# A change to a kernel

A Trainium2 kernel in raw Bass. Each change is traced through the code before it is run; then its result is given, and at the end why.

## The inputs

From the reference program:

~~~python
D_MODEL = 1024
BATCH = 1
SEQ = 1024
DEPTH = 1
DEC_BATCH = 8
DEC_SEQ = 8
PAST_LEN = 2048
PAGE_SIZE = 128
HEAD_DIM = 64
MIX_WIDTH = D_MODEL
ATT_HEADS = MIX_WIDTH // (2 * HEAD_DIM)
ATT_KV_HEADS = ATT_HEADS // 4
ATT_GROUP = ATT_HEADS // ATT_KV_HEADS
WINDOW = 128
ATT_BLOCK = WINDOW
ATT_Q = ATT_HEADS * HEAD_DIM
ATT_KV = ATT_KV_HEADS * HEAD_DIM
DN_HEADS = 8
DN_DK = HEAD_DIM
DN_DV = HEAD_DIM
DN_WIDTH = DN_HEADS * DN_DV
DN_QKV = 2 * DN_HEADS * DN_DK + DN_WIDTH
CONV_W = 4
DN_CHUNK = 64
IN_WIDTH = ATT_Q + 2 * ATT_KV + DN_QKV + DN_WIDTH + 2 * DN_HEADS
N_KEYS = 128
N_EXPERTS = N_KEYS * N_KEYS
PEER_HEADS = 8
PEER_QDIM = 256
PEER_TOPK = 16
PEER_BLOCK = 256
PLE_DIM = 256
EPS = 1e-6
kernel_name = 'hymba_swa_gdn_peer_step'
~~~

The reference program's inputs, by name, type and shape:

~~~text
x_prompt: float32 [1, 1024, 1024]
x_sample: float32 [8, 8, 1024]
p_prompt: float32 [1, 1, 1024, 256]
p_sample: float32 [1, 8, 8, 256]
cache_swa_k: float32 [1, 8, 128, 2, 64]
cache_swa_v: float32 [1, 8, 128, 2, 64]
state_conv: float32 [1, 8, 3, 1536]
state_delta: float32 [1, 8, 8, 64, 64]
norm_mix: float32 [1, 1024]
w_in: float32 [1, 1024, 2832]
conv_w: float32 [1, 4, 1536]
attn_sinks: float32 [1, 8]
dn_a_log: float32 [1, 8]
dn_dt_bias: float32 [1, 8]
dn_norm: float32 [1, 64]
w_out: float32 [1, 1024, 1024]
norm_ffn: float32 [1, 1024]
peer_wq: float32 [1, 1024, 2048]
peer_keys1: float32 [1, 8, 128, 128]
peer_keys2: float32 [1, 8, 128, 128]
peer_u: float32 [1, 16384, 1024]
peer_v: float32 [1, 16384, 1024]
norm_ple: float32 [1, 1024]
ple_in: float32 [1, 256, 1024]
ple_gate: float32 [1, 1024, 1024]
norm_final: float32 [1024]
~~~

## The kernel

This version passes the check below. Parts that the changes do not touch are left out, as marked.

~~~python
import concourse.bass as bass
from concourse import mybir
from contextlib import ExitStack
F32 = mybir.dt.float32
I32 = mybir.dt.int32
U32 = mybir.dt.uint32
ALU = mybir.AluOpType
ACT = mybir.ActivationFunctionType
AXX = mybir.AxisListType.X
P = 128
D = 1024
KD = D // P
SEQ = 1024
TILES = SEQ // P
DB, DS = 8, 8
NS = DB * DS
# ... lines 17 to 40 left out
def mixer_block(nc, sems, a, out, h_rows):
    with ExitStack() as ctx:
# ... lines 43 to 46 left out
        bank = [ctx.enter_context(nc.psum_tensor(f"mbank{b}", [P, 512], F32)) for b in range(8)]
        w_in = sb("w_in_sb", [P, KD, INW])
        w_flat = w_in[:, :, :].rearrange("p k n -> p (k n)")
        w_out = sb("w_out_sb", [P, KD, D])
        ident = sb("m_ident", [P, P])
        tri = sb("m_tri", [P, P])
        tri8 = sb("m_tri8", [P, NS])
        level = sb("m_level", [P, len(LEVELS), P])
        ones = sb("m_ones", [P, P])
        same8 = sb("m_same8", [P, NS])
        seq_of = sb("m_seq_of", [P, DB])
        pair_diag = sb("m_pair_diag", [P, P])
        g_mix = sb("g_mix_sb", [P, KD])
# ... lines 60 to 70 left out
        xh = sb("x_and_h", [P, D])
        x = xn = h = xh
        st = sb("m_stats", [P, 4])
        aT = sb("aT_sb", [P, KD, P])
        attT = sb("att_T", [P, 4, P])
# ... lines 76 to 80 left out
        kv = sb("kv_sb", [P, 2, P])
# ... lines 82 to 95 left out
        x_res = rT[:, 0:2, :, :].rearrange("p a c t -> p (a c t)")
# ... lines 97 to 107 left out
        bt = pT_flat[:, 0:1024].rearrange("p (h t) -> p h t", h=DH)
        t1 = pT_flat[:, 1024:2048].rearrange("p (h t) -> p h t", h=DH)
# ... lines 110 to 116 stand in the diff
        def over(n):
            at[0] += n
            assert at[0] <= KD * INW
            return w_flat[:, at[0] - n:at[0]]
        s2s = over(DB * PAIRS * P).rearrange("p (b c v) -> p b c v", b=DB, c=PAIRS)
        kgm = over(DB * PAIRS * NS).rearrange("p (b c t) -> p b c t", b=DB, c=PAIRS)
        qgm = over(DB * PAIRS * NS).rearrange("p (b c t) -> p b c t", b=DB, c=PAIRS)
# ... lines 124 to 135 left out
        names = ("const_in w_dn_in w_in_in w_out_in misc_in consts x_in rms xn_ready xT_ps aT_ready dqkv_ps "
                 "cin_ready kv_ps kv_sb q_ps q_sb z_ps z_sb silu_done conv_done rows_ps sq_done ssq_done rn_sqrt "
                 "soft_in soft_out gate_ready gsum_ps e_in exp_ready drow_ready rT_ps rT_a rT_v gram_ps "
                 "kgs_ps y0_ready b_ready t_ps t_sb zz_ps xx_ready y1_ps y1_sb ty_ps ty_sb yz_ps vn_ready "
                 "o_ps upd_ps osq_done ossq orms dn_ready dnT_ps dnT_sb score_ps sc_ready nm_ready "
                 "prob_done probs_ready pT_ps pT_sb att_ps att_sb proj_ps h_ready h_out sp_passed "
                 "state_out stc_in stc_ps stc_sb cache_in state_in vnew_in kcT_ps kcT_sb over_clear "
                 "ktm_ready supd_ps supd_done conv_ps conv_sb crow_out out_done mm_masked sexp sprobs "
                 "xres_in").split()
# ... lines 145 to 147 left out
        def _(sp):
            sp.dma_start(x[:, :], a["x_prompt"][0, 0:P, :]).then_inc(s["x_in"], 16)
            wv = a["w_in"][0].rearrange("(k p) n -> p k n", p=P)
            for k in range(KD):
# ... lines 152 to 159 left out
            wo = a["w_out"][0]
            for b in range(GRP):
                for g in range(KVH):
                    r = (g * GRP + b) * HD
                    sp.dma_start(w_out[g * HD:(g + 1) * HD, b, :], wo[r:r + HD, :]).then_inc(s["w_out_in"], 16)
            sp.dma_start(w_out[:, 4:8, :], wo[512:1024, :].rearrange("(k p) n -> p k n", p=P)).then_inc(s["w_out_in"], 16)
            def tile(i):
                sp.wait_ge(s["gram_ps"], i + 1)
                sp.sem_inc(s["sp_passed"], 1)
                sp.dma_start(x_res[:, :], a["x_prompt"][0, bass.ds(i * P, P), :]).then_inc(s["xres_in"], 16)
            def store(i):
# ... lines 171 to 188 stand in the diff
                q, c = divmod(hh, 2)
                sp.dma_start(out["s_p"][0, 0, hh], s2[c * HD:(c + 1) * HD, q, c * HD:(c + 1) * HD]).then_inc(s["state_out"], 16)
            sp.dma_start(x[0:NS, :], a["x_sample"].rearrange("b t d -> (b t) d")).then_inc(s["x_in"], 16)
# ... lines 192 to 204 left out
            sp.wait_ge(s["kv_sb"], TILES + 1)
# ... lines 206 to 212 left out
            sp.dma_start(x_res[0:NS, :], a["x_sample"].rearrange("b t d -> (b t) d")).then_inc(s["xres_in"], 16)
            sp.wait_ge(s["supd_done"], DB)
            for b in range(DB):
                for hh in range(DH):
                    q, c = divmod(hh, 2)
# ... lines 218 to 224 stand in the diff
        @block.gpsimd
        def _(pool):
# ... lines 227 to 229 left out
            g.memset(ident[:, :], 0.0)
# ... lines 231 to 234 left out
            g.affine_select(out=ident[:, :], in_=ident[:, :], compare_op=ALU.not_equal, fill=1.0,
                            base=0, pattern=[[-1, P]], channel_multiplier=1)
            pool.drain()
            pool.sem_inc(s["consts"], 1)
# ... lines 239 to 275 left out
            g.tensor_tensor(tri8[:, :], tri[:, 0:NS], same8[:, :], ALU.mult)
# ... lines 277 to 287 left out
            g.tensor_copy(dist_old[:, :], dist[:, 0:WIN])
            pool.drain()
# ... lines 290 to 296 stand in the diff
            g.memset(qgm[:, :, :, :], 0.0)
            pool.drain()
            pool.sem_inc(s["over_clear"], 1)
        @block.tensor
        def _(pe):
            t = nc.tensor
            pe.wait_ge(s["consts"], 1)
            def x_T(i, r):
                pe.wait_ge(s["xn_ready"], i + 1)
                for k in range(KD):
                    m = t.transpose(bank[6 + k // 4][:, (k % 4) * P:(k % 4) * P + r], xn[0:r, k * P:(k + 1) * P], ident[0:r, 0:r])
                m.then_inc(s["xT_ps"], 1)
            def dqkv(i, r, blocks):
                for n in blocks:
# ... lines 311 to 316 left out
                    for k in range(KD):
                        m = t.matmul(bank[6 + b % 2][:, c * P:c * P + r], w_in[:, k, w:w + P], aT[:, k, 0:r],
                                     start=(k == 0), stop=(k == KD - 1))
                    if c == 3:
                        m.then_inc(s["dqkv_ps"], 1)
            def queries(i, r, blocks):
                for c in blocks:
                    for k in range(KD):
                        m = t.matmul(bank[2][:, c * P:c * P + r], w_in[:, k, c * P:(c + 1) * P], aT[:, k, 0:r],
                                     start=(k == 0), stop=(k == KD - 1))
                    if c == GRP - 1:
                        m.then_inc(s["q_ps"], 1)
            def keys_values(i, r):
                for k in range(KD):
                    t.matmul(bank[3][0:r, 384:400], aT[:, k, 0:r], w_in[:, k, C_AB:INW],
                             start=(k == 0), stop=(k == KD - 1))
                for k in range(KD):
                    t.matmul(bank[3][0:r, 0:256], aT[:, k, 0:r], w_in[:, k, C_K:C_DN],
                             start=(k == 0), stop=(k == KD - 1))
                for k in range(KD):
                    m = t.matmul(bank[3][:, 256:256 + r], w_in[:, k, C_K:C_K + P], aT[:, k, 0:r],
                                 start=(k == 0), stop=(k == KD - 1))
                m.then_inc(s["kv_ps"], 1)
            def z_rows(i, r):
                pe.wait_ge(s["cin_ready"], 3 * i + 2)
                for k in range(KD):
                    m = t.matmul(bank[7][0:r, :], aT[:, k, 0:r], w_in[:, k, C_Z:C_AB],
                                 start=(k == 0), stop=(k == KD - 1))
                m.then_inc(s["z_ps"], 1)
            def front(i):
                x_T(i, P)
                pe.wait_ge(s["w_dn_in"], 16 * KD)
# ... lines 349 to 353 left out
            def front_sampled(i, r):
# ... lines 355 to 357 left out
                for n, b in enumerate((0, 1, 4)):
                    for k in range(KD):
                        m = t.matmul(bank[b][0:r, :], aT[:, k, 0:r], w_in[:, k, C_DN + n * 512:C_DN + (n + 1) * 512],
                                     start=(k == 0), stop=(k == KD - 1))
# ... lines 362 to 365 left out
                for c in range(CB):
                    if c == 8:
                        pe.wait_ge(s["cin_ready"], 3 * i + 1)
                    m = t.transpose(bank[6 + c // 4 % 2][:, (c % 4) * P:(c % 4) * P + r], crow[0:r, c * P:(c + 1) * P], ident[0:r, 0:r])
# ... lines 370 to 376 stand in the diff
                    for hh in range(AH):
                        g, p = divmod(hh, GRP)
# ... lines 379 to 381 left out
                else:
                    pe.wait_ge(s["stc_in"], 16)
                    for c in range(CB):
                        m = t.transpose(bank[3][:, c * 24:(c + 1) * 24], stconv[:, c * P:(c + 1) * P], ident[0:24, 0:24])
# ... lines 386 to 388 left out
                for c in range(CB):
                    m = t.transpose(bank[4 + c // 4][0:r, (c % 4) * P:(c % 4 + 1) * P], cs[:, c, 0:r], ident[:, :])
# ... lines 391 to 403 left out
                for hh in range(DH):
# ... lines 405 to 410 stand in the diff
                    for hh in range(AH):
                        for b in range(2):
                            m = t.transpose(bank[hh // 2][:, ((hh % 2) * 2 + b) * P:((hh % 2) * 2 + b + 1) * P],
                                            sc[:, hh, b * P:(b + 1) * P], ident[:, :])
                    m.then_inc(s["pT_ps"], 1)
                pe.wait_ge(s["drow_ready"], i + 1)
                for n, b in ((1, 4), (2, 5), (0, 6), (3, 7)):
                    for c in range(4):
                        m = t.transpose(bank[b][:, c * P:c * P + r], rows[0:r, n, c * P:(c + 1) * P], ident[0:r, 0:r])
# ... lines 420 to 422 left out
                for c in range(4):
                    m = t.transpose(bank[0][:, c * P:c * P + r], rows[0:r, 4, c * P:(c + 1) * P], ident[0:r, 0:r])
# ... lines 425 to 451 left out
                m.then_inc(s["kgs_ps"], 1)
# ... lines 453 to 459 stand in the diff
                    pe.wait_ge(s["b_ready"], NB * i + n + 1)
                    if n:
                        pe.wait_ge(s["xx_ready"], NX * i + n)
                    for hh in range(DH):
                        rhs = xx[0:r, hh, 0, 0:r] if n else ident[0:r, 0:r]
# ... lines 465 to 467 left out
                    if ahead and n == 1:
                        pe.wait_ge(s["y0_ready"], i + 1)
                        x_T(i + 1, P)
                    if ahead and n in gaps:
                        dqkv(i + 1, P, gaps[n][1])
# ... lines 473 to 486 left out
                if ahead:
                    pe.wait_ge(s["cin_ready"], 3 * i + 6)
                heads(6, lambda hh: xx[0:r, hh, 1, 0:r], y0, s["y1_ps"])
                if ahead:
                    queries(i + 1, P, (0,))
                if not sampled:
# ... lines 493 to 495 left out
                    if ahead:
# ... lines 497 to 499 left out
                    if ahead:
# ... lines 501 to 526 left out
                                     vn[0:r, c * P:(c + 1) * P], start=True, stop=True)
                    m.then_inc(s["upd_ps"], 1)
# ... lines 529 to 548 stand in the diff
                    m = t.transpose(bank[1 + b // 4][:, (b % 4) * P:(b % 4 + 1) * P], kc[:, b, :], ident[:, :])
                m.then_inc(s["kcT_ps"], 1)
# ... lines 551 to 561 left out
                for n in range(2 * DB):
                    t.transpose(bank[1][:, n * 32:(n + 1) * 32], ssc[0:32, n, 0:WIN], ident[0:32, 0:32])
                    m = t.transpose(bank[2][0:DS, n * 32:(n + 1) * 32], ssc[0:32, n, WIN:SKEYS], ident[0:32, 0:32])
# ... lines 565 to 574 left out
                pe.wait_ge(s["att_sb"], TILES + 1)
            NB = len(LEVELS)
# ... lines 577 to 592 stand in the diff
            row = lambda ap, n: ap.rearrange("(o n) -> o n", o=1).to_broadcast([P, n])
            act.dma_start(sinks[:, :], row(a["attn_sinks"][0], AH)).then_inc(s["const_in"], 16)
# ... lines 595 to 612 left out
            def x_rms(i, r):
                act.wait_ge(s["x_in"], 16 * (i + 1))
# ... lines 615 to 617 left out
            def conv_in(i, r, sampled, b):
                act.wait_ge(s["dqkv_ps"], 3 * i + b + 1)
                if sampled:
                    src = bank[6 + b % 2][:, :].rearrange("p (c t) -> p c t", c=4)[:, :, 0:r].rearrange("p c (q t) -> p c q t", t=DS)
                    for c in range(4):
                        dst = cin[:, b * 4 + c, 0:DB * 11].rearrange("p (q t) -> p q t", t=11)[:, :, 3:11]
                        m = ac.activation(dst, src[:, c], ACT.Copy)
                else:
                    m = ac.activation(cin[:, b * 4:b * 4 + 4, 3:3 + P],
                                      bank[6 + b % 2][:, :].rearrange("p (c t) -> p c t", c=4), ACT.Copy)
                m.then_inc(s["cin_ready"], 1)
            def queries(i, r, sampled):
                act.wait_ge(s["q_ps"], i + 1)
                if sampled:
                    for p in range(GRP):
                        m = ac.activation(qT_s[:, :, p, :], bank[2][:, p * P:p * P + NS].rearrange("p (b t) -> p b t", b=DB), ACT.Copy, scale=HD ** -0.5)
                else:
                    m = ac.activation(qT[:, :, 0:r], bank[2][:, :].rearrange("p (c t) -> p c t", c=GRP)[:, :, 0:r], ACT.Copy, scale=HD ** -0.5)
                m.then_inc(s["q_sb"], 1)
            def keys_values_z(i, r, sampled):
# ... lines 638 to 640 left out
                ac.activation(kT[:, P:P + r], bank[3][:, 256:256 + r], ACT.Copy)
                ac.activation(ab_raw[0:r, :], bank[3][0:r, 384:400], ACT.Copy)
                ac.activation(kv[0:r, :, :], bank[3][0:r, 0:256].rearrange("p (c t) -> p c t", c=2), ACT.Copy).then_inc(s["kv_sb"], 1)
                act.wait_ge(s["z_ps"], i + 1)
                ac.activation(z_raw[0:r, :], bank[7][0:r, :], ACT.Copy).then_inc(s["z_sb"], 1)
            def front(i, r, sampled):
                x_rms(i, r)
                if sampled:
                    for n, b in enumerate((0, 1, 4)):
                        act.wait_ge(s["conv_ps"], 2 + n)
                        m = ac.activation(crow[0:r, n * 512:(n + 1) * 512], bank[b][0:r, :], ACT.Copy)
# ... lines 652 to 656 left out
            def tile(i, r, sampled, ahead):
                if sampled:
                    act.wait_ge(s["stc_ps"], 1)
                    for c in range(CB):
                        m = ac.activation(cin[:, c, 0:DB * 11].rearrange("p (q t) -> p q t", t=11)[:, :, 0:3],
                                          bank[3][:, c * 24:(c + 1) * 24].rearrange("p (q t) -> p q t", t=3), ACT.Copy)
# ... lines 663 to 693 left out
                if not sampled:
                    act.wait_ge(s["pT_ps"], i + 1)
                    for b in range(4):
                        m = ac.activation(pT[:, 2 * b:2 * b + 2, :, :], bank[b][:, :].rearrange("p (h c t) -> p h c t", h=2, c=2), ACT.Copy)
                    m.then_inc(s["pT_sb"], 1)
                act.wait_ge(s["rT_ps"], 2 * i + 2)
                for n, b in ((1, 4), (2, 5), (4, 0)):
                    m = ac.activation(rT[:, n, :, 0:r], bank[b][:, :].rearrange("p (c t) -> p c t", c=4)[:, :, 0:r], ACT.Copy)
                m.then_inc(s["rT_a"], 1)
                if not sampled:
                    act.wait_ge(s["att_ps"], i + 1)
                    ac.activation(attT[:, :, :], bank[1][:, :].rearrange("p (c t) -> p c t", c=4), ACT.Copy)
                    ac.activation(kT[:, 0:P], kT[:, P:2 * P], ACT.Copy)
                    ac.activation(v_old[:, :], kv[:, 1, :], ACT.Copy)
                    ac.activation(dist[:, 0:WIN], dist_old[:, :], ACT.Copy).then_inc(s["att_sb"], 1)
                if ahead:
                    x_rms(i + 1, P)
                n_lv = 3 if sampled else len(LEVELS) - 1
                for n in range(1, n_lv):
                    act.wait_ge(s["t_ps"], NX * i + n + 1)
                    for b in range(2):
                        m = ac.activation(t1[0:r, 4 * b:4 * b + 4, 0:r],
                                          bank[b][0:r, :].rearrange("p (c t) -> p c t", c=4)[:, :, 0:r], ACT.Copy)
                    m.then_inc(s["t_sb"], 1)
                    if ahead and n in (3, 4, 5):
                        conv_in(i + 1, P, False, n - 3)
                if not sampled:
                    act.wait_ge(s["y1_ps"], i + 1)
                    ac.activation(y1[0:r, :], bank[6][0:r, :], ACT.Copy).then_inc(s["y1_sb"], 1)
                    act.wait_ge(s["ty_ps"], i + 1)
                    ac.activation(ty[0:r, :], bank[7][0:r, :], ACT.Copy).then_inc(s["ty_sb"], 1)
                if ahead:
# ... lines 726 to 730 left out
                if ahead:
                    keys_values_z(i + 1, P, False)
                if sampled:
                    act.wait_ge(s["kcT_ps"], 1)
                    for b in range(2):
                        m = ac.activation(kcT[:, 4 * b:4 * b + 4, :], bank[1 + b][:, :].rearrange("p (c t) -> p c t", c=4), ACT.Copy)
# ... lines 737 to 741 left out
                    ac.activation(spT[:, :, :], bank[1][:, :].rearrange("p (n r) -> p n r", r=32), ACT.Copy)
                    ac.activation(spTn[0:DS, :, :], bank[2][0:DS, :].rearrange("p (n r) -> p n r", r=32), ACT.Copy).then_inc(s["pT_sb"], 1)
                    act.wait_ge(s["att_ps"], TILES + 1)
                    for p in range(GRP):
                        src = bank[3][:, :].rearrange("p (b g r) -> p b g r", b=DB, g=2)[:, :, 0, p * DS:(p + 1) * DS]
# ... lines 747 to 753 stand in the diff
            with act.Fori(0, TILES - 1) as i:
                tile(i, P, False, True)
            tile(TILES - 1, P, False, False)
            act.wait_ge(s["conv_ps"], 1)
            for b in range(3):
                m = ac.activation(stage3[0:3, b * 512:(b + 1) * 512], bank[b][0:3, :], ACT.Copy)
# ... lines 760 to 763 left out
            front(TILES, NS, True)
            tile(TILES, NS, True, False)
        @block.vector
        def _(dve):
# ... lines 768 to 780 left out
            def x_T(i, r):
                dve.wait_ge(s["xT_ps"], i + 1)
# ... lines 783 to 786 left out
            def conv(i, sampled, b, taps):
                if taps[0] == 0:
                    dve.wait_ge(s["cin_ready"], 3 * i + b + 1)
                for j in taps:
                    for c in range(4 * b, 4 * b + 4):
                        if sampled:
                            src = cin[:, c, 0:DB * 11].rearrange("p (q t) -> p q t", t=11)[:, :, j:j + DS]
                            dst = cacc[:, c, 0:NS].rearrange("p (q t) -> p q t", t=DS)
                        else:
                            src, dst = cin[:, c, j:j + P], cacc[:, c, :]
                        if j == 0:
                            m = v.tensor_scalar(dst, src, cw[:, j, c:c + 1], None, ALU.mult)
                        else:
                            m = v.scalar_tensor_tensor(dst, src, cw[:, j, c:c + 1], dst, ALU.mult, ALU.add)
                    if j < TAPS - 1:
                        dve.drain()
                if b == 2 and taps[-1] == TAPS - 1:
                    m.then_inc(s["conv_done"], 1)
                    if not sampled:
                        dve.drain()
                        v.tensor_copy(cin[:, :, 0:TAPS - 1], cin[:, :, P:P + TAPS - 1])
            def front(i, r, sampled):
                x_norm(i, r)
                x_T(i, r)
                if sampled:
# ... lines 812 to 818 stand in the diff
                v.tensor_scalar(gt[0:r, 1, :], gt[0:r, 0, :], -1.0, None, ALU.mult)
                dve.drain()
# ... lines 821 to 823 left out
                v.tensor_scalar(gt[0:r, 3, :], gt[0:r, 3, :], 1.0, None, ALU.add)
                dve.drain()
                v.tensor_tensor(gt[0:r, 0, :], gt[0:r, 0, :], gt[0:r, 2, :], ALU.add)
# ... lines 827 to 834 left out
                if not sampled:
                    dve.wait_ge(s["score_ps"], i + 1)
                    for hh in range(AH):
                        m = v.scalar_tensor_tensor(sc[:, hh, :], dist[:, :], SLOPE[hh],
                                                   bank[hh // 2][:, (hh % 2) * 256:(hh % 2 + 1) * 256], ALU.mult, ALU.add)
# ... lines 840 to 848 left out
                v.tensor_reduce(rn[0:r, 0, :], hd(sq[0:r, :]), AXX, ALU.add).then_inc(s["ssq_done"], 1)
# ... lines 850 to 859 left out
                                      bank[7][c * HD:(c + 1) * HD, 64:64 + DH].rearrange("p (h e) -> p h e", e=2)[:, :, c])
                for hh in range(DH):
# ... lines 862 to 867 stand in the diff
                    dve.drain()
                    v.reciprocal(am[:, 0, :], am[:, 5, :])
# ... lines 870 to 880 left out
                v.tensor_tensor(gt[0:r, 1, :], gt[0:r, 10, :], gt[0:r, 8, :], ALU.mult)
                dve.drain()
# ... lines 883 to 888 stand in the diff
                                cum[0:r, 0:r].rearrange("p (o t) -> p o t", o=1).to_broadcast([r, DH, r]), ALU.mult)
# ... lines 890 to 914 left out
                ident_b = ident[0:r, 0:r].rearrange("p (o t) -> p o t", o=1)
                n_lv = 3 if sampled else len(LEVELS) - 1
                for n in range(n_lv):
                    dve.wait_ge(s["t_ps"], NX * i + n + 1)
                    if n == 0:
# ... lines 920 to 926 left out
                        if ahead:
                            x_norm(i + 1, P)
                    else:
# ... lines 930 to 938 stand in the diff
                            zv = bank[2 + b][0:r, :].rearrange("p (h c t) -> p h c t", h=2, c=2)[:, :, :, 0:r]
                            m = v.tensor_tensor(xv, xv, zv, ALU.subtract)
                        m.then_inc(s["xx_ready"], 1)
                        if ahead and n == 1:
                            x_T(i + 1, P)
                if sampled:
                    dve.wait_ge(s["y1_ps"], i + 1)
# ... lines 946 to 955 stand in the diff
                            dve.wait_ge(s["supd_ps"], b - 1)
# ... lines 957 to 961 left out
                v.tensor_reduce(rn[0:r, 0, 0:DH], hd(sq[0:r, 0:512]), AXX, ALU.add).then_inc(s["ossq"], 1)
                if not sampled:
# ... lines 964 to 968 left out
                    v.tensor_tensor(s2[:, :, :], s2[:, :, :], s2n[:, :, :], ALU.add)
# ... lines 970 to 972 left out
                v.tensor_tensor(hd(dn[0:r, :]), hd(bank[0][0:r, :]), bc(rn[0:r, 2, 0:DH], HD), ALU.mult)
                dve.drain()
                v.tensor_tensor(hd(dn[0:r, :]), hd(dn[0:r, :]),
                                dnn[0:r, :].rearrange("p (o d) -> p o d", o=1).to_broadcast([r, DH, HD]), ALU.mult)
# ... lines 977 to 992 stand in the diff
                    dve.wait_ge(s["o_ps"], TILES + 1)
# ... lines 994 to 997 left out
                v.tensor_tensor(s2s[:, b, :, :], s2s[:, b, :, :], s2n[:, :, :], ALU.add).then_inc(s["supd_done"], 1)
                dve.drain()
            def sampled_softmax():
                dve.wait_ge(s["score_ps"], TILES + 1)
                for n in range(2 * DB):
                    v.scalar_tensor_tensor(ssc[0:32, n, :], dist_s[:, :], slope_s[:, n % 2:n % 2 + 1],
                                           bank[1 + 3 * (n % 2) + n // 6][0:32, (n // 2 % 3) * SKEYS:(n // 2 % 3 + 1) * SKEYS], ALU.mult, ALU.add)
# ... lines 1005 to 1014 left out
                v.tensor_reduce(sm[0:32, 4, :], ssc[0:32, :, :], AXX, ALU.add)
                dve.drain()
                v.tensor_tensor(sm[0:32, 5, :], sm[0:32, 4, :], sm[0:32, 3, :], ALU.add)
# ... lines 1018 to 1020 left out
                v.tensor_tensor(ssc[0:32, :, :], ssc[0:32, :, :], bc(sm[0:32, 2, :], SKEYS), ALU.mult).then_inc(s["sprobs"], 1)
# ... lines 1022 to 1032 stand in the diff
    ON_PE = (0, 1, 2, 3, 4, 5, 7, 9, 11, 13)
    PB = PLE // P
    NPE = len(ON_PE)
    with ExitStack() as ctx:
# ... lines 1037 to 1040 left out
        bank = [ctx.enter_context(nc.psum_tensor(f"pbank{b}", [P, 512], F32)) for b in range(8)]
        wq = sb("wq_sb", [P, KD, PH * 2 * P])
        keysT = sb("keysT_sb", [P, 16, P])
        ident = sb("p_ident", [P, P])
# ... lines 1045 to 1053 left out
        wg = sb("ple_gate_sb", [P, KD, D])
        wi = sb("ple_in_sb", [P, PB, D])
        g_ple = sb("g_ple_sb", [P, KD])
# ... lines 1057 to 1059 left out
        cT = sb("cT_sb", [P, KD, P])
# ... lines 1061 to 1101 left out
        def y_rows(i):
            return out["y_p"][0, bass.ds(i * P, P), :]
        @block.sync
        def _(sp):
# ... lines 1106 to 1119 left out
            for k in range(KD):
# ... lines 1121 to 1124 left out
            def gate_io(i, y_dst, p_src, r):
# ... lines 1126 to 1128 left out
                sp.dma_start(h_cur[:, :], h_rows[bass.ds(i * P + P, P), :]).then_inc(s["h_in"], 16)
                sp.wait_ge(s["y_ready"], i + 1)
                sp.dma_start(y_dst, y).then_inc(s["y_out"], 16)
            with sp.Fori(1, TILES - 1) as i:
                gate_io(i - 1, y_rows(i - 1), a["p_prompt"][0, 0, bass.ds(i * P, P), :], P)
                sp.wait_ge(s["cur_ready"], i + 2)
                sp.dma_start(c_nxt[:, :], h_rows[bass.ds(i * P + 2 * P, P), :]).then_inc(s["c_in"], 16)
            gate_io(TILES - 2, y_rows(TILES - 2), a["p_prompt"][0, 0, SEQ - P:SEQ, :], P)
            gate_io(TILES - 1, y_rows(TILES - 1), a["p_sample"][0].rearrange("b t d -> (b t) d"), NS)
            sp.wait_ge(s["y_ready"], ALLT)
            sp.dma_start(out["y_s"].rearrange("b t d -> (b t) d"), y[0:NS, :]).then_inc(s["y_out"], 16)
            sp.wait_ge(s["y_out"], 16 * ALLT)
        @block.gpsimd
        def _(pool):
# ... lines 1143 to 1145 left out
            g.memset(ident[:, :], 0.0)
            g.iota(iota_i[:, :], pattern=[[1, TOPK]], base=0, channel_multiplier=0)
            pool.drain()
            g.affine_select(out=ident[:, :], in_=ident[:, :], compare_op=ALU.not_equal, fill=1.0,
# ... lines 1150 to 1152 left out
            pool.sem_inc(s["p_consts"], 1)
            pool.sem_inc(s["vacc_free"], 1)
            for k in range(RING):
                pool.sem_inc(used[k], 1)
            def gathers(i, part, r, table):
                with pool.Fori(0, SLOTS // STEP) as j:
                    pool.wait_ge(s["idx_ready"], PH * i + j + 1)
                    pool.sem_inc(s["passed"], 1)
                    for half in range(2):
                        g.tensor_copy(stage[half][:, :], idx[:, bass.ds(i * SLOTS + j * STEP + half * RING, RING)]).then_inc(s["staged"], 1)
                        pool.wait_ge(s["staged"], turn(i, part, j, half) + 1)
                        for k in range(RING):
                            pool.wait_ge(used[k], turn(i, part, j, half) + 1)
                            pool.sem_inc(s["passed"], 1)
                            g.indirect_dma_start(rows[0:r, k, :], None, table,
                                                 bass.IndirectOffsetOnAxis(ap=stage[half][0:r, k:k + 1], axis=0)).then_inc(got[k], 16)
            pool.wait_ge(s["keysT_ps"], 1)
            with pool.Fori(0, TILES) as i:
                gathers(i, 0, P, u_tab)
                gathers(i, 1, P, v_tab)
            gathers(TILES, 0, NS, u_tab)
            gathers(TILES, 1, NS, v_tab)
        @block.tensor
        def _(pe):
# ... lines 1177 to 1179 left out
            for n in range(16):
                m = t.transpose(bank[n // 4][:, (n % 4) * P:(n % 4 + 1) * P], keys[:, n, :], ident[:, :])
            m.then_inc(s["keysT_ps"], 1)
            pe.wait_ge(s["keysT_sb"], 1)
            def scores(i, first=False):
                pe.wait_ge(s["c_ready"], i + 1)
                for k in range(KD):
                    m = t.transpose(bank[6 + k // 4][:, (k % 4) * P:(k % 4 + 1) * P], c_nxt[:, k * P:(k + 1) * P], ident[:, :])
                m.then_inc(s["cT_ps"], 1)
                pe.wait_ge(s["cT_sb"], i + 1)
                for b in range(4):
                    if first and b % 2 == 0:
                        pe.wait_ge(s[f"wq_in{b // 2}"], 16)
                    for c in range(4):
                        n = b * 4 + c
                        for k in range(KD):
                            m = t.matmul(bank[4 + b % 2][:, c * P:(c + 1) * P], wq[:, k, n * P:(n + 1) * P], cT[:, k, :],
                                         start=(k == 0), stop=(k == KD - 1))
# ... lines 1198 to 1205 left out
            def accumulate(i, r):
# ... lines 1207 to 1209 left out
                with pe.Fori(0, SLOTS // STEP) as j:
                    for n, k in enumerate(ON_PE):
                        pe.wait_ge(s["diag_ready"], (i * (SLOTS // STEP) + j) * NPE + n + 1)
                        pe.wait_ge(got[k % RING], 16 * (turn(i, 1, j, k // RING) + 1))
                        if r < P:
                            pe.sem_inc(s["pe_passed"], 1)
# ... lines 1216 to 1222 left out
            def gate_products(i, r):
                pe.wait_ge(s["en_ready"], i + 1)
                pe.wait_ge(s["p_in"], 16 * i + 16)
                if r < P:
                    pe.sem_inc(s["pe_passed"], 1)
                for k in range(KD):
                    t.transpose(bank[4 + k // 4][:, (k % 4) * P:(k % 4) * P + r], en[0:r, k * P:(k + 1) * P], ident[0:r, 0:r])
                for k in range(PB):
                    m = t.transpose(bank[6][:, k * P:k * P + r], ple[0:r, k * P:(k + 1) * P], ident[0:r, 0:r])
# ... lines 1232 to 1234 left out
                pe.wait_ge(s["wg_in"], 16 * (KD + 1))
                for n in range(2):
                    for k in range(KD):
                        t.matmul(bank[n][0:r, :], cT[:, k, 0:r], wg[:, k, n * 512:(n + 1) * 512], start=(k == 0), stop=(k == KD - 1))
# ... lines 1239 to 1245 left out
            with pe.Fori(1, TILES) as i:
# ... lines 1247 to 1252 left out
            accumulate(TILES, NS)
            gate_products(TILES, NS)
        @block.scalar
        def _(act):
# ... lines 1257 to 1259 left out
            for b in range(4):
                m = ac.activation(keysT[:, 4 * b:4 * b + 4, :], bank[b][:, :].rearrange("p (c t) -> p c t", c=4), ACT.Copy)
# ... lines 1262 to 1272 left out
            def queries(i):
                for b in range(4):
                    act.wait_ge(s["q_ps"], 4 * i + b + 1)
                    ac.activation(qT[:, 4 * b:4 * b + 4, :], bank[4 + b % 2][:, :].rearrange("p (c t) -> p c t", c=4), ACT.Copy).then_inc(s["q_sb"], 1)
# ... lines 1277 to 1286 left out
            def gate_sigmoid(i, r):
                act.wait_ge(s["enT_ps"], i + 1)
                ac.activation(pleT[:, :, 0:r], bank[6][:, 0:PLE].rearrange("p (k t) -> p k t", k=PB)[:, :, 0:r], ACT.Copy).then_inc(s["pT_sb"], 1)
# ... lines 1290 to 1298 left out
            def take_over(i):
                ac.activation(c_cur[:, :], c_nxt[:, :], ACT.Copy).then_inc(s["cur_ready"], 1)
# ... lines 1301 to 1303 left out
            def diagonals(i, r):
                act.wait_ge(s["w_ready"], i + 1)
                act.sem_inc(s["act_passed"], 1)
                with act.Fori(0, SLOTS // STEP) as j:
                    for n, k in enumerate(ON_PE):
                        act.wait_ge(used[k % RING], turn(i, 1, j, k // RING))
                        act.sem_inc(s["act_passed"], 1)
                        ac.activation(diag[0:r, n, 0:r], ident[0:r, 0:r], ACT.Copy,
                                      scale=wgt[0:r, bass.ds(j * STEP + k, 1)]).then_inc(s["diag_ready"], 1)
# ... lines 1313 to 1352 left out
        def _(dve):
# ... lines 1354 to 1361 left out
            def best(i, j):
# ... lines 1363 to 1405 left out
                v.scalar_tensor_tensor(idx[:, bass.ds(i * SLOTS + j * TOPK, TOPK)], e12[:, 0, :], float(NK), e12[:, 1, :],
                                       ALU.mult, ALU.add).then_inc(s["idx_ready"], 1)
# ... lines 1408 to 1445 left out
            def gate_sum(i, r):
# ... lines 1447 to 1450 left out
                v.tensor_tensor(y[0:r, :], y[0:r, :], h_cur[0:r, :], ALU.add).then_inc(s["sum_ready"], 1)
# ... lines 1452 to 1456 left out
            def tile(i, r, first, last):
                dve.wait_ge(s["cur_ready"], i + 1)
                dve.sem_inc(s["dve_passed"], 1)
                if first:
# ... lines 1461 to 1467 left out
                    dve.sem_inc(s["gate_sub"], 1)
# ... lines 1469 to 1483 left out
                dve.sem_inc(s["dots_ready"], 1)
# ... lines 1485 to 1487 left out
                if not last:
                    dve.wait_ge(s["s_sb"], i + 2)
                    dve.sem_inc(s["dve_passed"], 1)
                dve.wait_ge(s["h_in"], 16 * i + 16)
                dve.sem_inc(s["dve_passed"], 1)
                with dve.Fori(0, SLOTS // STEP) as j:
# ... lines 1494 to 1498 left out
                    for k in range(STEP):
# ... lines 1500 to 1502 left out
                        v.scalar_tensor_tensor(h_cur[0:r, :], rows[0:r, k % RING, :], w16[0:r, k:k + 1], h_cur[0:r, :],
                                               ALU.mult, ALU.add).then_inc(used[k % RING], 1)
                        dve.drain()
                if not last:
                    dve.sem_inc(s["gate_sub"], 1)
# ... lines 1508 to 1512 left out
                dve.sem_inc(s["cur_free"], 1)
# ... lines 1514 to 1554 left out
~~~

## The check

Each version is built for the chip and then run in the instruction-level simulator with its race detector on. The run must end, and the outputs must be finite and agree with the reference within bounds. A version can fail by a data race, a semaphore race, a deadlock, NaN or inf, wrong values, a read of memory that it has not written, or a refusal by the build. The simulator fills memory that was never written with NaN and refuses most reads of bytes that still belong to an earlier tile.

## Change 1, to the kernel above

~~~diff
--- before.py
+++ after.py
@@ -110,7 +110,7 @@
         xx = sc[:, :, :].rearrange("p h (c t) -> p h c t", c=2)
         sc_flat = sc[:, :, :].rearrange("p h t -> p (h t)")
         z_raw, dn = sc_flat[:, 0:512], sc_flat[:, 512:1024]
-        dnT = sc_flat[:, 1024:1536].rearrange("p (c t) -> p c t", c=4)
+        dnT = xh[:, 512:1024].rearrange("p (c t) -> p c t", c=4)
         s2n = vb[:, :].rearrange("p (c t) -> p c t", c=PAIRS)
         stage3 = cin[:, :, :].rearrange("p c t -> p (c t)")[:, 0:DQKV]
         at = [0]
@@ -171,18 +171,22 @@
                 sp.wait_ge(s["h_ready"], i + 1)
                 sp.sem_inc(s["sp_passed"], 1)
                 sp.dma_start(h_rows[bass.ds(i * P, P), :], h[:, :]).then_inc(s["h_out"], 16)
-            with sp.Fori(0, TILES - 1) as i:
-                sp.wait_ge(s["h_out"], 16 * i + 16)
+            def next_x(i):
+                sp.dma_start(x[:, :], a["x_prompt"][0, bass.ds(i * P + P, P), :]).then_inc(s["x_in"], 16)
+            sp.wait_ge(s["xT_ps"], 1)
+            next_x(0)
+            tile(0)
+            with sp.Fori(1, TILES - 1) as i:
+                store(i - 1)
+                sp.wait_ge(s["h_out"], 16 * i)
                 sp.sem_inc(s["sp_passed"], 1)
-                sp.wait_ge(s["xT_ps"], i + 1)
-                sp.sem_inc(s["sp_passed"], 1)
-                sp.dma_start(x[:, :], a["x_prompt"][0, bass.ds(i * P + P, P), :]).then_inc(s["x_in"], 16)
+                next_x(i)
                 tile(i)
-                store(i)
+            store(TILES - 2)
             tile(TILES - 1)
             store(TILES - 1)
             sp.wait_ge(s["h_ready"], TILES)
-            sp.wait_ge(s["h_out"], 16 * (TILES + 1))
+            sp.wait_ge(s["h_out"], 16 * TILES)
             sp.dma_start(out["k_p"][0, 0].rearrange("t g d -> t (g d)"), kv[:, 0, :]).then_inc(s["state_out"], 16)
             sp.dma_start(out["v_p"][0, 0].rearrange("t g d -> t (g d)"), kv[:, 1, :]).then_inc(s["state_out"], 16)
             for hh in range(DH):
@@ -218,7 +222,7 @@
                     sp.dma_start(out["s_s"][0, b, hh], s2s[c * HD:(c + 1) * HD, b, q, c * HD:(c + 1) * HD]).then_inc(s["out_done"], 16)
             sp.wait_ge(s["h_ready"], TILES + 1)
             sp.dma_start(h_rows[SEQ:SEQ + P, :], h[:, :]).then_inc(s["h_out"], 16)
-            sp.wait_ge(s["h_out"], 16 * (TILES + 2))
+            sp.wait_ge(s["h_out"], 16 * (TILES + 1))
             sp.wait_ge(s["state_out"], 16 * (2 + DH))
             sp.wait_ge(s["out_done"], 16 * (2 + 2 * DB + DB * DH))
             sp.wait_ge(s["crow_out"], 16 * DB)
@@ -290,7 +294,6 @@
             g.memset(dist[:, 0:WIN], FAR)
             pool.drain()
             pool.sem_inc(s["consts"], 1)
-            pool.sem_inc(s["h_out"], 16)
             pool.wait_ge(s["z_ps"], TILES + 1)
             g.memset(s2s[:, :, :, :], 0.0)
             g.memset(kgm[:, :, :, :], 0.0)
@@ -370,7 +373,14 @@
                     if c % 4 == 3:
                         m.then_inc(s["dqkv_ps"], 1)
                 z_rows(i, r)
-            def tile(i, r, sampled, ahead):
+            def out_products(i, r):
+                pe.wait_ge(s["dnT_sb"], i + 1)
+                for n in range(2):
+                    for k in range(KD):
+                        m = t.matmul(bank[2 + n][0:r, :], (attT if k < 4 else dnT)[:, k % 4, 0:r], w_out[:, k, n * 512:(n + 1) * 512],
+                                     start=(k == 0), stop=(k == KD - 1))
+                    m.then_inc(s["proj_ps"], 1)
+            def tile(i, r, sampled, ahead, before):
                 pe.wait_ge(s["q_sb"], i + 1)
                 pe.wait_ge(s["kv_sb"], i + 1)
                 if not sampled:
@@ -405,6 +415,9 @@
                     m = t.matmul(bank[hh // 4][0:r, (hh % 4) * P:(hh % 4) * P + r],
                                  gt[0:r, 5, hh:hh + 1].to_broadcast([r, r]), cum[0:r, 0:r], start=True, stop=True)
                 m.then_inc(s["gsum_ps"], 1)
+                if before:
+                    out_products(i - 1, P)
+                    pe.wait_ge(s["h_ready"], i)
                 if not sampled:
                     pe.wait_ge(s["probs_ready"], i + 1)
                     pe.wait_ge(s["e_in"], i + 1)
@@ -453,7 +466,7 @@
                 n_lv = 3 if sampled else len(LEVELS) - 1
                 if not sampled:
                     pe.wait_ge(s["att_sb"], i + 1)
-                gaps = {2: ((0, 1), (2,)), 3: ((3, 4), (5,)), 4: ((6, 7), (8,)), 5: ((9, 10), (11,))}
+                gaps = {2: ((), (0, 1, 2)), 3: ((3, 4), (5,)), 4: ((6, 7), (8,)), 5: ((9, 10), (11,))}
                 for n in range(n_lv):
                     if ahead and n in gaps:
                         dqkv(i + 1, P, gaps[n][0])
@@ -529,20 +542,12 @@
                 if ahead:
                     keys_values(i + 1, P)
                     z_rows(i + 1, P)
-                    pe.wait_ge(s["kv_sb"], i + 2)
                 pe.wait_ge(s["dn_ready"], i + 1)
                 if sampled:
                     sampled_attention()
                 for c in range(4):
-                    m = t.transpose(bank[3][:, c * P:c * P + r], dn[0:r, c * P:(c + 1) * P], ident[0:r, 0:r])
+                    m = t.transpose(bank[5][:, c * P:c * P + r], dn[0:r, c * P:(c + 1) * P], ident[0:r, 0:r])
                 m.then_inc(s["dnT_ps"], 1)
-                pe.wait_ge(s["dnT_sb"], i + 1)
-                pe.wait_ge(s["w_out_in"], 16 * 9)
-                for n in range(2):
-                    for k in range(KD):
-                        m = t.matmul(bank[4 + n][0:r, :], (attT if k < 4 else dnT)[:, k % 4, 0:r], w_out[:, k, n * 512:(n + 1) * 512],
-                                     start=(k == 0), stop=(k == KD - 1))
-                m.then_inc(s["proj_ps"], 1)
             def sampled_attention():
                 pe.wait_ge(s["cache_in"], 32)
                 for b in range(DB):
@@ -577,16 +582,21 @@
             NX = len(LEVELS) - 1
             front(0)
             pe.wait_ge(s["consts"], 2)
-            with pe.Fori(0, TILES - 1) as i:
-                tile(i, P, False, True)
-            tile(TILES - 1, P, False, False)
+            pe.wait_ge(s["w_out_in"], 16 * 9)
+            tile(0, P, False, True, False)
+            with pe.Fori(1, TILES - 1) as i:
+                tile(i, P, False, True, True)
+            tile(TILES - 1, P, False, False, True)
+            out_products(TILES - 1, P)
+            pe.wait_ge(s["h_ready"], TILES)
             for b in range(3):
                 for k in range(KD):
                     m = t.matmul(bank[b][0:3, :], aT[:, k, P - TAPS + 1:P], w_in[:, k, C_DN + b * 512:C_DN + (b + 1) * 512],
                                  start=(k == 0), stop=(k == KD - 1))
             m.then_inc(s["conv_ps"], 1)
             front_sampled(TILES, NS)
-            tile(TILES, NS, True, False)
+            tile(TILES, NS, True, False, False)
+            out_products(TILES, NS)
         @block.scalar
         def _(act):
             ac = nc.scalar
@@ -747,7 +757,7 @@
                         m = ac.activation(attT[:, p, 0:NS].rearrange("p (b t) -> p b t", b=DB), src, ACT.Copy)
                     m.then_inc(s["att_sb"], 1)
                 act.wait_ge(s["dnT_ps"], i + 1)
-                ac.activation(dnT[:, :, 0:r], bank[3][:, :].rearrange("p (c t) -> p c t", c=4)[:, :, 0:r], ACT.Copy).then_inc(s["dnT_sb"], 1)
+                ac.activation(dnT[:, :, 0:r], bank[5][:, :].rearrange("p (c t) -> p c t", c=4)[:, :, 0:r], ACT.Copy).then_inc(s["dnT_sb"], 1)
             NX = len(LEVELS) - 1
             front(0, P, False)
             act.wait_ge(s["consts"], 2)
@@ -812,7 +822,16 @@
                     dve.wait_ge(s["stc_sb"], 1)
                 for b in range(3):
                     conv(i, sampled, b, range(TAPS))
-            def tile(i, r, sampled, ahead):
+            def residual(i, r, n, sampled=False):
+                dve.wait_ge(s["proj_ps"], 2 * i + n + 1)
+                if n == 0:
+                    dve.wait_ge(s["xres_in"], 16 * (i + 1))
+                m = v.tensor_tensor(h[0:r, n * 512:(n + 1) * 512], x_res[0:r, n * 512:(n + 1) * 512], bank[2 + n][0:r, :], ALU.add)
+                if n == 1:
+                    if sampled:
+                        m = v.memset(h[r:P, :], 0.0)
+                    m.then_inc(s["h_ready"], 1)
+            def tile(i, r, sampled, ahead, before):
                 dve.wait_ge(s["kv_sb"], i + 1)
                 v.tensor_tensor(gt[0:r, 0, :], ab_raw[0:r, 0:DH], dtb[0:r, :], ALU.add)
                 dve.drain()
@@ -862,6 +881,8 @@
                     m = v.tensor_scalar(dt_[0:r, hh, 0:r], bank[hh // 4][0:r, (hh % 4) * P:(hh % 4) * P + r],
                                         gt[0:r, 6, hh:hh + 1], 0.0, ALU.subtract, ALU.min)
                 m.then_inc(s["e_in"], 1)
+                if before:
+                    residual(i - 1, P, 0)
                 if not sampled:
                     dve.wait_ge(s["prob_done"], i + 1)
                     v.tensor_tensor(am[:, 5, :], am[:, 4, :], am[:, 3, :], ALU.add)
@@ -883,6 +904,8 @@
                 for n, b, f in ((1, 5, rn[0:r, 2, DH:16]), (2, 5, gt[0:r, 11, :]), (0, 4, gt[0:r, 10, :]),
                                 (3, 5, gt[0:r, 0, :]), (4, 4, gt[0:r, 1, :]), (5, 5, gt[0:r, 7, :])):
                     v.tensor_tensor(hd(rows[0:r, n, :]), hd(bank[b][0:r, :]), bc(f, HD), ALU.mult)
+                    if before and n == 0:
+                        residual(i - 1, P, 1)
                 v.tensor_tensor(hd(vb[0:r, :]), hd(bank[6][0:r, :]), bc(gt[0:r, 4, :], HD), ALU.mult).then_inc(s["drow_ready"], 1)
                 cum = tri8 if sampled else tri
                 v.tensor_tensor(dt_[0:r, :, 0:r], dt_[0:r, :, 0:r],
@@ -930,9 +953,10 @@
                         if n + 1 < (n_lv if sampled else n_lv + 1):
                             cut(n + 1)
                         if ahead and n == 4:
-                            conv(i + 1, False, 0, (0, 1))
+                            conv(i + 1, False, 0, (0, 1, 2))
                         if ahead and n == 5:
-                            conv(i + 1, False, 0, (2, 3))
+                            conv(i + 1, False, 0, (3,))
+                            conv(i + 1, False, 1, (0, 1))
                         dve.wait_ge(s["zz_ps"], (NX - 1) * i + n)
                         for b in range(4):
                             xv = xx[0:r, 2 * b:2 * b + 2, :, 0:r]
@@ -946,10 +970,12 @@
                     v.tensor_copy(vn[0:r, :], bank[6][0:r, :]).then_inc(s["vn_ready"], 1)
                 else:
                     if ahead:
-                        conv(i + 1, False, 1, (0, 1))
+                        conv(i + 1, False, 1, (2, 3))
                     dve.wait_ge(s["yz_ps"], i + 1)
                     v.tensor_tensor(vn[0:r, :], y1[0:r, :], bank[6][0:r, :], ALU.subtract).then_inc(s["vn_ready"], 1)
                     v.tensor_tensor(s2n[:, :, :], s2[:, :, :], bc(eg[:, :], P), ALU.mult)
+                    if ahead:
+                        conv(i + 1, False, 2, (0, 1))
                 if sampled:
                     for b in range(DB):
                         if b >= 2:
@@ -977,16 +1003,9 @@
                 dve.drain()
                 v.tensor_tensor(dn[0:r, :], dn[0:r, :], zs[0:r, :], ALU.mult).then_inc(s["dn_ready"], 1)
                 if ahead:
-                    conv(i + 1, False, 1, (2, 3))
-                    conv(i + 1, False, 2, (0, 1, 2, 3))
+                    conv(i + 1, False, 2, (2, 3))
                 if sampled:
                     sampled_softmax()
-                    v.memset(h[NS:P, :], 0.0)
-                dve.wait_ge(s["proj_ps"], i + 1)
-                dve.wait_ge(s["xres_in"], 16 * (i + 1))
-                for n in range(2):
-                    m = v.tensor_tensor(h[0:r, n * 512:(n + 1) * 512], x_res[0:r, n * 512:(n + 1) * 512], bank[4 + n][0:r, :], ALU.add)
-                m.then_inc(s["h_ready"], 1)
             def state_update(b):
                 dve.wait_ge(s["supd_ps"], b + 1)
                 if b == 0:
@@ -1022,11 +1041,16 @@
             NX = len(LEVELS) - 1
             front(0, P, False)
             dve.wait_ge(s["consts"], 2)
-            with dve.Fori(0, TILES - 1) as i:
-                tile(i, P, False, True)
-            tile(TILES - 1, P, False, False)
+            tile(0, P, False, True, False)
+            with dve.Fori(1, TILES - 1) as i:
+                tile(i, P, False, True, True)
+            tile(TILES - 1, P, False, False, True)
+            for n in range(2):
+                residual(TILES - 1, P, n)
             front(TILES, NS, True)
-            tile(TILES, NS, True, False)
+            tile(TILES, NS, True, False, False)
+            for n in range(2):
+                residual(TILES, NS, n, sampled=True)
 def peer_block(nc, sems, a, out, h_rows):
     RING = 8
     STEP = 16
~~~

### Trace

1. Hunks in order.
 - `dnT` moves from `sc_flat[:, 1024:1536]` to `xh[:, 512:1024]`; `x`, `xn` and `h` are also `xh`.
 - SP: tile 0 is peeled, `store(i - 1)` runs inside trip i, and the `h_out` thresholds drop by 16.
 - SP tail: the final `h_out` wait becomes `16 * (TILES + 1)`.
 - Pool: the initial `h_out` increment of 16 goes.
 - PE: new `out_products` on banks 2 and 3, `proj_ps` twice per tile, called one tile late, followed by a wait on `h_ready`.
 - PE: `gaps[2]` is regrouped; dn transposes go to bank 5; the `kv_sb` wait and the old projection go; the loop is peeled and the `w_out_in` wait moved.
 - ACT: the dnT copy reads bank 5.
 - DVE: `residual` in halves, convolution taps regrouped, the loop peeled.

2. `h_out` counts. Tile stores give 16·TILES = 128. Trip i=1 waits for 16 after `store(0)`; trip 6 waits for 96 after `store(5)`. The tail waits for 128, then 144 after the sampled store. With pool's 16 gone every printed threshold is met exactly. No deficit.

3. `proj_ps`: `residual` waits for `2 * i + n + 1`. Tile 0 gives 1 and 2, tile 7 gives 15 and 16, the sampled tile 17 and 18. PE increments once per n. The counts agree.

4. Could the new `h_ready` wait on PE deadlock? In tile i PE signals `gsum_ps`, runs `out_products(i - 1)`, and waits for `h_ready` i. DVE reaches half 0 after `e_in`, then waits for `prob_done`, then does half 1 after `rows` n=0. Those rows use banks 4 and 5, written by the `cs` transposes before this PE point, and the softmax goes through ACT ahead of its `pT_ps` wait. No printed wait needs a later PE product. Closed as far as printed.

5. Banks 2 and 3 at `out_products`. Scores fill banks 0 to 3; DVE reads them into `sc`, and `dist`-dependent work follows. PE's wait on that read falls in lines 391 to 403, left out, ahead of the `gsum_ps` writes to banks 0 and 1. Later `pT` transposes rewrite banks 2 and 3, but `pe.wait_ge(s["h_ready"], i)` holds them until both residual halves have read. The final conv products in banks 0 to 2 have the `h_ready` TILES wait. Consistent.

6. Does dropping the `kv_sb` wait expose bank 3? The dn transposes now use bank 5, and bank 3's next writes are scores in tile i+1, behind `pe.wait_ge(s["kv_sb"], i + 1)` under the new i. Bank 5 receives them after `dn_ready`, when DVE has finished its earlier reads; in the sampled tile `sampled_attention` ends on `att_sb`. The next tile's `cs` transposes rewrite bank 5 while ACT may still be copying dnT, unless they wait for an ACT result. The `cs` wait is in lines 386 to 388, left out; a wait on `silu_done` would be enough, since the Trainium skill's PSUM page says the ScalarE queue is strict FIFO. Not counted as a fault.

7. Lifetimes of `dn` and `attT`. `sc` is rewritten by DVE only after `score_ps` of the next tile, and PE completes matmuls in program order, so the dn transposes are finished. `attT` is rewritten after `att_ps` i+1, which PE issues after `out_products(i)`. Both closed.

8. `x_res` lies in `rT[:, 0:2]`. DVE finishes half 1 before `drow_ready`; PE transposes rows after that; ACT writes `rT` after `rT_ps`. The next load waits for `gram_ps`. Ordered.

9. Convolution. At n=5, block 1 taps 0 and 1 wait for `cin_ready` 3(i+1)+2, given by ACT at its n=4, from dqkv blocks 4 to 7, issued by the first part of `gaps[4]`. Block 2 waits for 3(i+1)+3, which PE itself requires before `y1`. All four taps of each block still run in order, with drains after the first three. No cycle.

10. `xh`, ordinary trips. Tile i: `residual(i-1)` writes h, `store(i-1)` reads it, `h_out` 16·i is awaited, `next_x(i)` loads, `x_in` releases `x_rms(i + 1)`, PE transposes xn, and only later PE signals `dnT_ps`. ACT's dnT write therefore follows the store's read through `h_out` and `x_in`. In tile 0 there is no h and `next_x(0)` takes the place. Half 0 of the residual writes columns 0:512 while PE reads dnT in 512:1024; half 1 waits for the second product. Closed for i = 0 to 6.

11. `xh`, tile 7 (TILES-1). There is no `ahead`, so no `next_x` and no `x_in` wait. During it DVE finishes `residual(6)`, `h_ready` becomes 7, and SP runs `store(TILES - 2)`, a DMA reading all of `h[:, :]`. SP then goes to `tile(TILES - 1)` and `store(TILES - 1)`, with no `h_out` wait between. At the tile's end ACT does `act.wait_ge(s["dnT_ps"], i + 1)` and writes `dnT`, columns 512:1024 of the same `xh`. What makes that write wait for the store's completion?

12. Test of paths. `h_out` 112 is awaited by no printed instruction at this point; SP's next wait on it is 128, much later. PE's `h_ready` 7 says only that h was written. `xres_in` 128 is issued by SP after that store on the same queue; the Trainium skill's DMA page says a later descriptor's completion means an earlier one on that engine's queue has finished reading. That could cover the earlier version, where DVE waited for `xres_in` before writing h. But now only `residual(7)` waits for it, after dnT is already written and consumed. `dn_ready` and `dnT_ps` carry no SP event. The write is thus unordered against the DMA read of the same bytes.

13. Does the sampled tile repeat this? SP awaits `h_out` 128 before loading `x_sample`, and that `x_in` guards the later dnT. It does not.

14. Weighing: counts, banks and deadlock tests close on the printed lines. The one open access is ACT's dnT of the last prompt tile against `store(TILES - 2)`. In time it is probably late enough for values to be right, but no semaphore orders it, so a race detector is expected to report it. The remaining doubt is a hidden wait or a detector satisfied by timing. Forecast: a data race.

Verdict before the run: it fails with a data race (chance of passing: 27 in 100).

### Result

The version failed with a data race.

~~~text
RaceCondition: Single-core race (core 0)
WRITE(x_and_h) without proper synchronization with prior op READ(x_and_h) that updates mixer_h_out to 112, but this WRITE only waited on mixer_h_out >= 96. The prior op is SDMA packets on HWDGE queue of SP (qSPDynamicHW) engines 0,1,2,3,4,5,6,7,8,9,10,11,12,13,14,15 (#48 on engine 0).
Prior Instruction I-127 :  SP DMACopy out=[dt.float32@h_after_mixer_set+786432:[[1024, 128], [1, 1024]]] in=[dt.float32@x_and_h_set:[[1024, 128], [1, 1024]]] queue=qSPDynamicHW mode=Copy oob_is_err=True cce_op=AluOpType.bypass single_packet=False ant_dge_precooked=True  update:S[mixer_h_out]+=16
Current Instruction I-2715 : ACT Activation wait:S[mixer_dnT_ps]>=8 out=[dt.float32@x_and_h_set+512:[[1024, 128], [1, 512]]] in=[dt.float32@mbank5_set:[[512, 128], [1, 512]], 0, 1, 0] func=ActivationFunctionType.Copy  update:S[mixer_dnT_sb]++1
~~~

## Trying a fix

Steps 11 and 12 found it: the READ, I-127, is `store(TILES - 2)` raising `mixer_h_out` to 112; the WRITE, I-2715, is ACT's `dnT` copy at `dnT_ps` 8, ordered only after `h_out` 96. ACT can itself wait for 112, since no `next_x` carries that order here.

~~~diff
--- before.py
+++ after.py
@@ -757,4 +757,6 @@
                         m = ac.activation(attT[:, p, 0:NS].rearrange("p (b t) -> p b t", b=DB), src, ACT.Copy)
                     m.then_inc(s["att_sb"], 1)
+                if not sampled and not ahead:
+                    act.wait_ge(s["h_out"], 16 * i)
                 act.wait_ge(s["dnT_ps"], i + 1)
                 ac.activation(dnT[:, :, 0:r], bank[5][:, :].rearrange("p (c t) -> p c t", c=4)[:, :, 0:r], ACT.Copy).then_inc(s["dnT_sb"], 1)
~~~

Only tile 7 gets the new wait, for 16 * 7 = 112, which covers the stores of tiles 0 to 6. `store(6)` needs `h_ready` 7, given before PE's `pT` transposes, so no cycle arises. The next `h_out` increment follows `h_ready` 8 and hence ACT's wait, so it cannot race. `residual(7)` inherits the order through `dnT_sb` and `proj_ps`. The remaining risk is a fault in the sampled tail that this race hid. Chance of passing: 85 in 100.

The patched version passed the check.

The run confirms that ACT's wait for `h_out` 112 in tile 7 closes the race; the patched version was not run on a chip. It cures the fault and keeps all of change 1. It gives up only the freedom of tile 7's `dnT` copy to overlap `store(6)`. A DVE wait for the same count ahead of tile 7's `dn_ready` increment would reach ACT through `dnT_ps`, untried.

## Why change 1 failed

Bytes that a DMA store reads may be rewritten only once the writer is ordered after those reads. The store's own full completion count gives that order. So does the full count of a later DMA spread over the same rings, because within one ring a later packet's write comes after an earlier packet's read. ACT's `dnT` copy in tile 7 had neither: `h_ready` 7 merely lets the store start. The Trainium skill's DMA page gives both halves of the rule.

In the passing kernel `dnT` lay in `sc_flat`, and DVE's write of `h` waited for `xres_in` 128, queued on SP after `store(6)`; that this covered it is inferred. A late store on a chip could put `dnT` values into `h_rows` (not run).

The trace in hindsight. The forecast was right. Steps 11 and 12 decided it, and their conclusion holds. Step 12's "carry no SP event" is too wide: `residual(6)` waits for `xres_in` 112 ahead of `dn_ready`. What is missing is any event that orders ACT after `store(6)`.

Step 7 is false in "only after `score_ps` of the next tile": in the sampled tile DVE rewrites `sc` through `xx` in `v.tensor_tensor(xv, xv, zv, ALU.subtract)`, ahead of `sampled_softmax`'s `score_ps` wait; the `zz_ps` wait orders that write. Its `att_ps` i+1 is also one too low as a count: `attT` is rewritten in tile i+1, after `att_ps` i+2, and that is the increment that follows `out_products(i)`.

Step 9 is false in "blocks 4 to 7, issued by the first part of `gaps[4]`": blocks 4 and 5 come from `gaps[3]`, only 6 and 7 from `gaps[4]`.

Steps 4, 5 and 6 rest partly on left-out lines; the patched version's pass agrees with them. The failing run settles step 14's doubt about a hidden wait.

To carry over. When a buffer is moved into bytes that a DMA store reads, trace the store's completion semaphore, or that of a later DMA on the same rings, to the new writer for every trip, looped or peeled, above all the last, where the next load and its wait are absent.
